# Transformer layer: two gated feed-forward blocks around eight-head causal attention

A Trainium2 kernel in raw Bass, and a series of changes to it. Each change is traced through the code, then its result is given.

The residual `h` stays in SBUF while a norm and gated feed-forward block, an eight-head attention block, a second norm and feed-forward block and a final norm pass over it. Each engine runs its own instruction stream, and only semaphores order the streams: SP loads, the scalar engine writes high halves of operands, Pool and the vector engine subtract to get low halves, and PE multiplies with three matmuls per product. The buffers `scratch` and `work` are reused across phases under different names. In each head, seven projection and transpose groups alternate between PSUM banks 7 and 6, then 18 slots pipeline 14 score steps with the first query projection in bank 6, the previous head's output groups in bank 7 and the next head's V projection. `grouped` counts groups that PE has finished and `evacuated` counts groups that the vector engine has read, both offset per head by `group_base`.

## The inputs

The reference program's inputs, by name, type and shape:

~~~text
x: float32 [1, 1024, 1024]
meta_tokens: float32 [16, 1024]
ffn1_norm: float32 [1, 1024]
ffn1_w_in: float32 [1, 1024, 5632]
ffn1_w_out: float32 [1, 2816, 1024]
mix_norm: float32 [1, 1024]
ffn2_norm: float32 [1, 1024]
ffn2_w_in: float32 [1, 1024, 5632]
ffn2_w_out: float32 [1, 2816, 1024]
sb_w_qkv: float32 [1, 1024, 3072]
sb_w_o: float32 [1, 1024, 1024]
diff_w_qkv: float32 [0, 1024, 3072]
diff_lambda: float32 [0, 4, 128]
diff_subln: float32 [0, 256]
diff_w_o: float32 [0, 1024, 1024]
swa_w_qkv: float32 [0, 1024, 1280]
swa_sinks: float32 [0, 16]
swa_w_o: float32 [0, 1024, 1024]
final_norm: float32 [1024]
~~~

## The kernel

This version passes the check below. Parts that the changes do not touch are left out, as marked.

~~~python
from contextlib import ExitStack
import concourse.bass as bass
from concourse import mybir
F32 = mybir.dt.float32
F32R = mybir.dt.float32r
ALU = mybir.AluOpType
ACT = mybir.ActivationFunctionType
P = 128
BANK = 512
FRAMES, META, D_MODEL = 1024, 16, 1024
TOKENS = FRAMES + META
KT = D_MODEL // P
D_FF = 2816
FF_PAIRS = D_FF // (2 * P)
HEADS = 8
EPS = 1e-5
Q_SCALE = float(P) ** -0.5
NEG = -1e30
ALL_CHUNKS = [(0, 348), (348, 348), (696, 344)]
FRAME_CHUNKS = [(0, BANK), (BANK, BANK)]
META_TILE = FRAMES // P
X_TILES = [range(0, 3), range(3, 6), range(6, META_TILE + 1)]
def attention_steps():
    steps = []
    for chunk in (1, 0):
        q_begin, q_end = chunk * BANK, (chunk + 1) * BANK
        for tile in range(q_end // P - 1, -1, -1):
            first = min(max(tile * P, q_begin), q_end - 2 * P)
            mask = None if tile * P < q_begin else P - (tile * P - first)
            steps.append((chunk, tile, first, q_end - first, mask))
        steps.append((chunk, META_TILE, q_begin, BANK, None))
    return steps
STEPS = attention_steps()
S = len(STEPS)
COMPLETIONS = sum(tile != META_TILE for _, tile, _, _, _ in STEPS)
LAST_OF_CHUNK = {chunk: max(t for t in range(S) if STEPS[t][0] == chunk) for chunk in (0, 1)}
SLOTS = S + 4
G_Q1, G_K, G_VT, G_O = 0, 1, 4, 7
O_GROUPS, V_GROUPS = 16, 3
Q0_BANK, O_BANK = 6, 7
VT_GROUPS = [(0, 4), (4, 8), (8, 9)]
V_SLOT = S + 1
OLD_GROUPS = V_GROUPS + G_O + V_GROUPS
GROUPS = G_O + O_GROUPS + V_GROUPS
def first_v_group(first):
    return G_O if first else G_O + O_GROUPS
def group_base(h):
    return V_GROUPS if isinstance(h, int) and h == 0 else GROUPS * h - (GROUPS - OLD_GROUPS)
GROUPS_BEFORE_LAST_O = GROUPS * HEADS - (GROUPS - OLD_GROUPS) - V_GROUPS
def bank_of(g):
    return 6 + (g + 1) % 2
def completions_before(t):
    return sum(STEPS[s][1] != META_TILE for s in range(t))
def wait(engine, semaphore, value):
    if isinstance(value, int) and value <= 0:
        return
    engine.wait_ge(semaphore, value)
def build(nc, x, meta, gains_in, w1_in, w1_out, w2_in, w2_out, w_qkv, w_o, g_final, out):
    ctx = ExitStack()
    with ctx:
        def sbuf(name, shape, dtype):
            return ctx.enter_context(nc.sbuf_tensor(name, shape, dtype))
        def sem(name):
            return ctx.enter_context(nc.semaphore(name))
        h = sbuf("h", [P, KT, TOKENS], F32)
        u_hi = sbuf("u_hi", [P, KT, TOKENS], F32R)
        u_lo = sbuf("u_lo", [P, KT, TOKENS], F32R)
        scratch = sbuf("scratch", [P, 8192], F32)
        work = sbuf("work", [P, 18720], F32R)
        tri = sbuf("tri", [P, P], F32R)
        tri_rest = sbuf("tri_rest", [P, P], F32R)
        ident_r = sbuf("ident_r", [P, P], F32R)
        mask = sbuf("mask", [P, 3 * P], F32R)
        ident = sbuf("ident", [P, P], F32)
        ones = sbuf("ones", [P, P], F32)
        gains = sbuf("gains", [P, 3, KT], F32)
        stats = sbuf("stats", [P, KT, 4], F32)
        eps = sbuf("eps", [P, 1], F32)
        psum = ctx.enter_context(nc.psum_tensor("psum", [P, 8, BANK], F32))
        def piece(arena, at, *dims):
            size = 1
            for n in dims:
                size *= n
            flat = arena[:, at:at + size]
            if len(dims) == 2:
                return flat.rearrange("p (a b) -> p a b", a=dims[0])
            if len(dims) == 3:
                return flat.rearrange("p (a b c) -> p a b c", a=dims[0], b=dims[1])
            return flat
        x_tiles = piece(scratch, 0, 4, D_MODEL)
        sq = piece(scratch, 4096, 3, BANK)
        rstd = piece(scratch, 5632, 2, BANK)
        un = piece(scratch, 6656, 3, BANK)
        stage_g = piece(scratch, 0, KT, 2 * P)
        stage_u = piece(scratch, 2048, KT, 2 * P)
        stage_d = piece(scratch, 4096, 2, D_MODEL)
        silu_g = piece(scratch, 6144, 2, BANK)
        hidden = piece(scratch, 7168, 2, BANK)
        stage_a = piece(scratch, 0, 2, D_MODEL)
        zs = piece(scratch, 2048, 4, BANK)
        sp = piece(scratch, 4096, 3, BANK)
        wf = piece(scratch, 5632, 2, BANK)
        v_t = piece(scratch, 6656, TOKENS)
        out_tiles = piece(scratch, 0, 4, D_MODEL)
        gain_row = piece(scratch, 4096, D_MODEL)
        square_out = piece(scratch, 6144, 2, BANK)
        wg = piece(work, 0, 2, KT, 2 * P)
        wu = piece(work, 4096, 2, KT, 2 * P)
# ... lines 109 to 137 left out
        grouped = sem("grouped")
        evacuated = sem("evacuated")
        q0_grouped = sem("q0_grouped")
        q0_evacuated = sem("q0_evacuated")
# ... lines 142 to 167 left out
        CONSTANTS = 8
        NORM_BANK = 3
        def attention_over(engine):
            engine.wait_ge(evacuated, GROUPS_BEFORE_LAST_O + O_GROUPS)
        def ffn_over(engine, n):
            chunks = len(ALL_CHUNKS) if n == 0 else len(FRAME_CHUNKS)
            engine.wait_ge(ffns[n]["added"], FF_PAIRS * chunks * KT)
        def norm_over(engine, n):
            engine.wait_ge(norms[n]["lo"], KT * (len(FRAME_CHUNKS) if n == 2 else len(ALL_CHUNKS)))
# ... lines 177 to 179 left out
            def load_x(t):
                rows = META if t == META_TILE else P
                src = meta[:, :] if t == META_TILE else x[t * P:(t + 1) * P, :]
                if t >= 4:
                    sp_eng.wait_ge(x_transposed, t - 3)
                sp_eng.dma_start(x_tiles[0:rows, t % 4, :], src).then_inc(x_loaded[t % 4], 16)
            def ffn_sources(n, i):
                w_in, w_out = (w1_in, w1_out) if n == 0 else (w2_in, w2_out)
                gate = w_in[:, bass.ds(i * (2 * P), 2 * P)].rearrange("(k p) f -> p k f", p=P)
                up = w_in[:, bass.ds((i + FF_PAIRS) * (2 * P), 2 * P)].rearrange("(k p) f -> p k f", p=P)
                down = w_out[bass.ds(i * (2 * P), 2 * P), :].rearrange("(t p) d -> p t d", p=P)
                return gate, up, down
            def ffn_rest(n):
                s = ffns[n]
                with sp_eng.Fori(1, FF_PAIRS) as i:
                    gate, up, down = ffn_sources(n, i)
                    sp_eng.wait_ge(s["g_split"], i)
                    sp_eng.dma_start(stage_g, gate).then_inc(s["g_loaded"], 16)
                    sp_eng.wait_ge(s["u_split"], i)
                    sp_eng.dma_start(stage_u, up).then_inc(s["u_loaded"], 16)
                    sp_eng.wait_ge(s["d_split"], i)
                    sp_eng.dma_start(stage_d, down).then_inc(s["d_loaded"], 16)
# ... lines 202 to 212 left out
            def load_a(unit, kind, head):
                slot = unit[0] % 2
                if kind == 3:
                    src = w_o[bass.ds(head * P, P), :]
                else:
                    src = w_qkv[:, bass.ds((head + kind * HEADS) * P, P)].rearrange("(k p) f -> p k f", p=P)
                dst = stage_a[:, slot, :]
                if kind != 3:
                    dst = dst.rearrange("p (k f) -> p k f", k=KT)
                wait(sp_eng, a_split, unit[0] - 1 + 4 * unit[1])
                sp_eng.dma_start(dst, src).then_inc(a_loaded[slot], 16)
# ... lines 224 to 249 left out
        def _(pool):
# ... lines 251 to 253 left out
            pool.wait_ge(const_set, 3)
            nc.gpsimd.affine_select(out=ident[:], in_=ident[:], compare_op=ALU.not_equal, fill=1.0, base=0,
                                    pattern=[[-1, P]], channel_multiplier=1).then_inc(const_set, 1)
            nc.gpsimd.affine_select(out=tri[:], in_=ones[:], compare_op=ALU.is_ge, fill=0.0, base=0,
                                    pattern=[[-1, P]], channel_multiplier=1).then_inc(const_set, 1)
            nc.gpsimd.affine_select(out=tri_rest[:], in_=ones[:], compare_op=ALU.is_gt, fill=0.0, base=0,
                                    pattern=[[1, P]], channel_multiplier=-1).then_inc(const_set, 1)
            nc.gpsimd.affine_select(out=mask[:], in_=h[:, 0, 0:3 * P], compare_op=ALU.is_gt, fill=NEG, base=-P,
                                    pattern=[[1, 3 * P]], channel_multiplier=-1).then_inc(const_set, 1)
            pool.wait_ge(const_set, 4)
# ... lines 264 to 266 left out
                def split_gate_up(turn):
                    pool.wait_ge(s["g_hi"], turn + 1)
                    nc.gpsimd.tensor_tensor(wg[:, 1], stage_g, wg[:, 0].bitcast(F32), ALU.subtract)\
                        .then_inc(s["g_split"], 1)
                    pool.wait_ge(s["u_hi"], turn + 1)
                    nc.gpsimd.tensor_tensor(wu[:, 1], stage_u, wu[:, 0].bitcast(F32), ALU.subtract)\
                        .then_inc(s["u_split"], 1)
                def split_down(turn):
                    pool.wait_ge(s["d_hi"], turn + 1)
                    nc.gpsimd.tensor_tensor(wd[:, 1], stage_d, wd[:, 0].bitcast(F32), ALU.subtract)\
                        .then_inc(s["d_split"], 1)
# ... lines 278 to 283 left out
            def split_weights(unit, kind):
                dst = (wq, w_kv, w_kv, wo)[kind]
                src = stage_a[:, unit[0] % 2, :]
                if kind != 3:
                    src = src.rearrange("p (k f) -> p k f", k=KT)
                pool.wait_ge(a_hi, unit[0] + 1 + 4 * unit[1])
                nc.gpsimd.tensor_tensor(dst[:, 1], src, dst[:, 0].bitcast(F32), ALU.subtract)\
                    .then_inc(a_split, 1)
            def head(hd, last):
                for s in range(SLOTS):
                    if s < S:
                        n, rows = STEPS[s][3], META if STEPS[s][1] == META_TILE else P
                        pool.wait_ge(sp_hi_done, S * hd + s + 1)
                        nc.gpsimd.tensor_tensor(sp_lo[0:rows, s % 2, 0:n], sp[0:rows, s % 3, 0:n],
                                                sp_hi[0:rows, s % 2, 0:n].bitcast(F32), ALU.subtract)\
                            .then_inc(sp_lo_done, 1)
                    if 2 <= s < S + 2:
                        t = s - 2
                        n, rows = STEPS[t][3], META if STEPS[t][1] == META_TILE else P
                        pool.wait_ge(w_hi_done, S * hd + t + 1)
                        nc.gpsimd.tensor_tensor(w_lo[0:rows, t % 2, 0:n], wf[0:rows, t % 2, 0:n],
                                                w_hi[0:rows, t % 2, 0:n].bitcast(F32), ALU.subtract)\
                            .then_inc(w_lo_done, 1)
                    if s == 5 and not last:
                        split_weights((3, hd), 2)
                    if s == 9 and not last:
                        split_weights((4, hd), 0)
                if last:
                    split_weights((3, hd), 3)
                else:
                    split_weights((5, hd), 3)
                    split_weights((6, hd), 1)
            split_weights((0, 0), 2)
            split_weights((1, 0), 0)
            split_weights((2, 0), 1)
            with pool.Fori(0, HEADS - 1) as hd:
                head(hd, last=False)
            head(HEADS - 1, last=True)
            ffn(1)
        @block.scalar
        def _(act):
            def take_high(c):
                for t in X_TILES[c]:
                    cols = META if t == META_TILE else P
                    act.wait_ge(x_transposed, t + 1)
                    src = psum[:, 6 * (t % 2) + 1, :].rearrange("p (k c) -> p k c", k=4)[:, :, 0:cols]
                    nc.scalar.activation(h[:, 4:8, t * P:t * P + cols], src, ACT.Copy).then_inc(h_high, 1)
                act.wait_ge(h_high, X_TILES[c][-1] + 1)
                act.wait_ge(h_low, X_TILES[c][-1] + 1)
            def norm(n, chunks, before_chunk, meanwhile):
                s = norms[n]
                def square(c, kt):
                    m, (at, cols) = c * KT + kt, chunks[c]
                    wait(act, s["summed"], m - 2)
                    nc.scalar.activation(sq[:, m % 3, 0:cols], h[:, kt, at:at + cols], ACT.Square)\
                        .then_inc(s["squared"], 1)
                def root(c):
                    cols = chunks[c][1]
                    act.wait_ge(s["summed"], KT * (c + 1))
                    if c >= 2:
                        act.wait_ge(s["un"], KT * (c - 1))
                    nc.scalar.activation(rstd[:, c % 2, 0:cols], psum[:, NORM_BANK + c, 0:cols], ACT.Sqrt,
                                         scale=1.0 / D_MODEL, bias=eps[:, 0:1]).then_inc(s["root"], 1)
                def hi(c, kt):
                    m, (at, cols) = c * KT + kt, chunks[c]
                    act.wait_ge(s["un"], m + 1)
                    nc.scalar.activation(u_hi[:, kt, at:at + cols], un[:, m % 3, 0:cols], ACT.Copy)\
                        .then_inc(s["hi"], 1)
                for c in (0, 1):
                    before_chunk(c)
                    for kt in range(KT):
                        square(c, kt)
                if n:
                    meanwhile()
                root(0)
                if len(chunks) > 2:
                    before_chunk(2)
                for kt in range(KT):
                    if len(chunks) > 2:
                        square(2, kt)
                    hi(0, kt)
                if not n:
                    meanwhile()
                for c in range(1, len(chunks)):
                    root(c)
                    for kt in range(KT):
                        hi(c, kt)
                norm_over(act, n)
            def split_gate_up(n, turn):
                s = ffns[n]
                act.wait_ge(s["g_loaded"], 16 * turn + 16)
                nc.scalar.activation(wg[:, 0], stage_g, ACT.Copy).then_inc(s["g_hi"], 1)
                act.wait_ge(s["u_loaded"], 16 * turn + 16)
                nc.scalar.activation(wu[:, 0], stage_u, ACT.Copy).then_inc(s["u_hi"], 1)
            def ffn(n, chunks):
                s = ffns[n]
                per_turn = 2 * len(chunks)
                def turn(i, last):
                    for c, (at, cols) in enumerate(chunks):
                        for ft in range(2):
                            m = 2 * c + ft
                            act.wait_ge(s["gate"], per_turn * i + m + 1)
                            nc.scalar.activation(silu_g[:, m % 2, 0:cols], psum[:, 2 * (m % 2), 0:cols], ACT.Silu)\
                                .then_inc(s["silu"], 1)
                            act.wait_ge(s["hidden"], per_turn * i + m + 1)
                            nc.scalar.activation(hid_hi[:, ft, at:at + cols], hidden[:, m % 2, 0:cols], ACT.Copy)\
                                .then_inc(s["hid_hi"], 1)
                            if m == 0:
                                act.wait_ge(s["d_loaded"], 16 * i + 16)
                                nc.scalar.activation(wd[:, 0], stage_d, ACT.Copy).then_inc(s["d_hi"], 1)
                    if not last:
                        split_gate_up(n, i + 1)
                with act.Fori(0, FF_PAIRS - 1) as i:
                    turn(i, last=False)
                turn(FF_PAIRS - 1, last=True)
            act.wait_ge(eps_set, 1)
            norm(0, ALL_CHUNKS, take_high, lambda: split_gate_up(0, 0))
            ffn(0, ALL_CHUNKS)
            def split_weights(unit, kind):
                dst = (wq, w_kv, w_kv, wo)[kind]
                index = unit[0] + 4 * unit[1]
                src = stage_a[:, unit[0] % 2, :]
                if kind != 3:
                    src = src.rearrange("p (k f) -> p k f", k=KT)
                act.wait_ge(a_loaded[unit[0] % 2], 16 * (unit[0] // 2 + 1) + 32 * unit[1])
                nc.scalar.activation(dst[:, 0], src, ACT.Copy).then_inc(a_hi, 1)
            def head(hd, first, last):
                base = group_base(hd)
                def group_ready(g):
                    act.wait_ge(grouped, base + g + 1)
                act.wait_ge(grouped, base)
                split_weights((2, 0) if first else (6, hd - 1), 1)
                group_ready(G_Q1)
                nc.scalar.activation(q[:, 0, BANK:], psum[:, bank_of(G_Q1), :], ACT.Copy, scale=Q_SCALE)\
                    .then_inc(proj_hi, 1)
                for c, (at, cols) in enumerate(ALL_CHUNKS):
                    group_ready(G_K + c)
                    nc.scalar.activation(k[:, 0, at:at + cols], psum[:, bank_of(G_K + c), 0:cols], ACT.Copy)\
                        .then_inc(proj_hi, 1)
                for c, (t0, t1) in enumerate(VT_GROUPS):
                    rows = META if t0 == META_TILE else P
                    group_ready(G_VT + c)
                    src = psum[0:rows, bank_of(G_VT + c), 0:(t1 - t0) * P].rearrange("p (t d) -> p t d", d=P)
                    nc.scalar.activation(v[0:rows, 0, t0:t1, :], src, ACT.Copy).then_inc(proj_hi, 1)
                for s in range(SLOTS):
                    if s < S:
                        _, tile, _, n, _ = STEPS[s]
                        rows = META if tile == META_TILE else P
                        z, z_sb, e = psum[0:rows, s % 2, 0:n], zs[0:rows, s % 4, 0:n], sp[0:rows, s % 3, 0:n]
                        act.wait_ge(scored, S * hd + s + 1)
                        wait(act, w_done, S * hd + (s - 3 if s >= 4 else 0))
                        nc.scalar.activation(z_sb, z, ACT.Copy).then_inc(z_read, 1)
                        wait(act, sp_lo_done, S * hd + (s - 2 if s >= 3 else 0))
                        nc.scalar.activation(e, z, ACT.Abs).then_inc(z_read, 1)
# ... lines 438 to 448 left out
                    if s == KT - 1:
                        act.wait_ge(q0_grouped, hd + 1)
                        nc.scalar.activation(q[:, 0, 0:BANK], psum[:, Q0_BANK, :], ACT.Copy, scale=Q_SCALE)\
                            .then_inc(proj_hi, 1)
                    if s == 5 and not last:
                        split_weights((3, hd), 2)
                    if s == 9 and not last:
                        split_weights((4, hd), 0)
                    for chunk, slot in ((1, LAST_OF_CHUNK[1] + 5), (0, SLOTS - 1)):
                        if s == slot:
                            act.wait_ge(weighed, S * hd + LAST_OF_CHUNK[chunk] + 1)
                            nc.scalar.activation(o[:, 0, chunk * BANK:(chunk + 1) * BANK], psum[:, 4 + chunk, :],
                                                 ACT.Copy).then_inc(o_hi_done, 1)
                if not first:
                    group_ready(G_O + O_GROUPS - 1)
                split_weights((3, hd) if last else (5, hd), 3)
            def split_first_weights():
                split_weights((0, 0), 2)
                split_weights((1, 0), 0)
# ... lines 468 to 489 left out
        def _(dve):
# ... lines 491 to 498 left out
                def lo(c, kt):
                    m, (at, cols) = c * KT + kt, chunks[c]
                    dve.wait_ge(s["hi"], m + 1)
                    nc.vector.tensor_tensor(u_lo[:, kt, at:at + cols], un[:, m % 3, 0:cols],
                                            u_hi[:, kt, at:at + cols].bitcast(F32), ALU.subtract)\
                        .then_inc(s["lo"], 1)
# ... lines 505 to 543 left out
            def take_v(c, groups_before):
                at, cols = ALL_CHUNKS[c]
                dve.wait_ge(grouped, groups_before + c + 1)
                nc.vector.tensor_copy(v_t[:, at:at + cols], psum[:, bank_of(G_O + c), 0:cols]).then_inc(evacuated, 1)
            def head(hd, first, last):
                base = group_base(hd)
                def group_ready(g):
                    dve.wait_ge(grouped, base + g + 1)
                def lo(dst, src, hi, scale=None, freed=evacuated):
                    if scale is None:
                        done = nc.vector.tensor_tensor(dst, src, hi.bitcast(F32), ALU.subtract)
                    else:
                        done = nc.vector.scalar_tensor_tensor(out=dst, in0=src, scalar=scale, in1=hi.bitcast(F32),
                                                              op0=ALU.mult, op1=ALU.subtract)
                    done.then_inc(freed, 1)
# ... lines 559 to 563 left out
                for c, (t0, t1) in enumerate(VT_GROUPS):
                    rows = META if t0 == META_TILE else P
                    dve.wait_ge(proj_hi, 8 * hd + 5 + c)
                    src = psum[0:rows, bank_of(G_VT + c), 0:(t1 - t0) * P].rearrange("p (t d) -> p t d", d=P)
                    lo(v[0:rows, 1, t0:t1, :], src, v[0:rows, 0, t0:t1, :])
                for s in range(SLOTS):
# ... lines 570 to 597 left out
                    if s == KT - 1:
                        dve.wait_ge(proj_hi, 8 * hd + 8)
                        lo(q[:, 1, 0:BANK], psum[:, Q0_BANK, :], q[:, 0, 0:BANK], Q_SCALE, q0_evacuated)
                    if s < O_GROUPS and not first:
                        group_ready(G_O + s)
                        add_output(s, O_BANK)
                    if V_SLOT <= s < V_SLOT + V_GROUPS and not last:
                        take_v(s - V_SLOT, base + first_v_group(first))
                    for chunk, slot in ((1, LAST_OF_CHUNK[1] + 5), (0, SLOTS - 1)):
                        if s == slot:
# ... lines 608 to 611 left out
            def add_output(g, bank):
                dt, chunk = g % KT, 1 - g // KT
                cols = slice(chunk * BANK, (chunk + 1) * BANK)
                nc.vector.tensor_tensor(h[:, dt, cols], psum[:, bank, :], h[:, dt, cols], ALU.add)\
                    .then_inc(evacuated, 1)
            dve.wait_ge(gains_loaded, 16)
            dve.wait_ge(h_low, META_TILE + 1)
# ... lines 619 to 636 left out
            def scale_rows(t):
                if t >= 4:
                    dve.wait_ge(out_stored[t % 4], 16 * (t // 4))
                dve.wait_ge(out_rstd, t + 1)
                for half in range(2):
                    cols = slice(half * BANK, (half + 1) * BANK)
                    nc.vector.scalar_tensor_tensor(out=out_tiles[:, t % 4, cols], in0=psum[:, (2 * t + half) % 8, :],
                                                   scalar=stats[:, t, 3:4], in1=gain_row[:, cols],
                                                   op0=ALU.mult, op1=ALU.mult).then_inc(out_scaled, 1)
# ... lines 646 to 655 left out
        def _(pe):
            def product(dst, w_halves, x_halves, start, stop):
                (wh, wl), (xh, xl) = w_halves, x_halves
                nc.tensor.matmul(dst, wh, xh, start=start, stop=False, skip_group_check=True)
                nc.tensor.matmul(dst, wh, xl, start=False, stop=False, skip_group_check=True)
                return nc.tensor.matmul(dst, wl, xh, start=False, stop=stop, skip_group_check=True)
            def transpose_x(c):
                for t in X_TILES[c]:
                    rows = META if t == META_TILE else P
                    pe.wait_ge(x_loaded[t % 4], 16 * (t // 4 + 1))
                    if t >= 2:
                        pe.wait_ge(h_low, t - 1)
                        pe.wait_ge(h_high, t - 1)
                    for kt in range(KT):
                        dst = psum[:, 6 * (t % 2) + kt // 4, (kt % 4) * P:(kt % 4) * P + rows]
                        last = nc.tensor.transpose(dst, x_tiles[0:rows, t % 4, kt * P:(kt + 1) * P],
                                                   ident[0:rows, 0:rows])
                    last.then_inc(x_transposed, 1)
            def norm(n, chunks):
                s = norms[n]
                for c, (_, cols) in enumerate(chunks):
                    if n == 0:
                        transpose_x(c)
                    for kt in range(KT):
                        m = c * KT + kt
                        pe.wait_ge(s["squared"], m + 1)
                        nc.tensor.matmul(psum[:, NORM_BANK + c, 0:cols], ones[:], sq[:, m % 3, 0:cols],
                                         start=kt == 0, stop=kt == KT - 1).then_inc(s["summed"], 1)
# ... lines 684 to 687 left out
                    for c, (at, cols) in enumerate(chunks):
                        pe.wait_ge(norms[n * 2]["lo"], KT * (c + 1))
                        for ft in range(2):
                            m = 2 * c + ft
                            if m >= 2:
                                pe.wait_ge(s["hidden"], per_turn * i + m - 1)
                            for w, split, done, bank in ((wg, "g_split", "gate", 0), (wu, "u_split", "up", 1)):
                                if m == 0:
                                    pe.wait_ge(s[split], i + 1)
                                f = slice(ft * P, (ft + 1) * P)
                                for kt in range(KT):
                                    last = product(psum[:, 2 * (m % 2) + bank, 0:cols],
                                                   (w[:, 0, kt, f], w[:, 1, kt, f]),
                                                   (u_hi[:, kt, at:at + cols], u_lo[:, kt, at:at + cols]),
                                                   start=kt == 0, stop=kt == KT - 1)
                                last.then_inc(s[done], 1)
                    pe.wait_ge(s["d_split"], i + 1)
                    for c, (at, cols) in enumerate(chunks):
                        pe.wait_ge(s["hid_lo"], per_turn * i + 2 * c + 2)
                        for dt in range(KT):
                            m = c * KT + dt
                            if m >= 4:
                                pe.wait_ge(s["added"], adds * i + m - 3)
                            d = slice(dt * P, (dt + 1) * P)
                            for ft in range(2):
                                last = product(psum[:, 4 + m % 4, 0:cols], (wd[:, 0, ft, d], wd[:, 1, ft, d]),
                                               (hid_hi[:, ft, at:at + cols], hid_lo[:, ft, at:at + cols]),
                                               start=ft == 0, stop=ft == 1)
                            last.then_inc(s["down"], 1)
            def output_group(g, bank):
                dt, chunk = g % KT, 1 - g // KT
                cols, d = slice(chunk * BANK, (chunk + 1) * BANK), slice(dt * P, (dt + 1) * P)
                product(psum[:, bank, :], (wo[:, 0, d], wo[:, 1, d]),
                        (o[:, 0, cols], o[:, 1, cols]), start=True, stop=True).then_inc(grouped, 1)
            def project(bank, w, at, cols, kts, done):
                for kt in kts:
                    last = product(psum[:, bank, 0:cols], (w[:, 0, kt, :], w[:, 1, kt, :]),
                                   (u_hi[:, kt, at:at + cols], u_lo[:, kt, at:at + cols]),
                                   start=kt == 0, stop=kt == KT - 1)
                if kts[-1] == KT - 1:
                    last.then_inc(done, 1)
            def project_v(c):
                project(bank_of(G_O + c), w_kv, *ALL_CHUNKS[c], range(KT), grouped)
            def head(hd, first, last):
                base = group_base(hd)
                def bank_free(g):
                    pe.wait_ge(evacuated, base + g - 1)
                units = 4 * hd
                bank_free(G_Q1)
                pe.wait_ge(a_split, 2 if first else units + 1)
                project(bank_of(G_Q1), wq, BANK, BANK, range(KT), grouped)
                pe.wait_ge(a_split, units + 3)
                for c, (at, cols) in enumerate(ALL_CHUNKS):
                    bank_free(G_K + c)
                    project(bank_of(G_K + c), w_kv, at, cols, range(KT), grouped)
                for c, (t0, t1) in enumerate(VT_GROUPS):
                    bank_free(G_VT + c)
                    for t in range(t0, t1):
                        rows = META if t == META_TILE else P
                        dst = psum[0:rows, bank_of(G_VT + c), (t - t0) * P:(t - t0 + 1) * P]
                        done = nc.tensor.transpose(dst, v_t[:, t * P:t * P + rows], ident[:])
                    done.then_inc(grouped, 1)
                def score(t):
                    _, tile, at, n, mask_at = STEPS[t]
                    rows = META if tile == META_TILE else P
                    keys = slice(tile * P, tile * P + rows)
                    if t == 0:
                        pe.wait_ge(evacuated, base + G_VT)
                    if t == LAST_OF_CHUNK[1] + 1:
                        pe.wait_ge(q0_evacuated, hd + 1)
                    if t >= 2:
                        pe.wait_ge(z_read, 2 * (S * hd + t - 1))
                    dst = psum[0:rows, t % 2, 0:n]
                    last = product(dst, (k[:, 0, keys], k[:, 1, keys]), (q[:, 0, at:at + n], q[:, 1, at:at + n]),
                                   start=True, stop=mask_at is None)
                    if mask_at is not None:
                        last = nc.tensor.matmul(psum[:, t % 2, 0:2 * P], ident_r[:], mask[:, mask_at:mask_at + 2 * P],
                                                start=False, stop=True, skip_group_check=True)
                    last.then_inc(scored, 1)
                def running_sum(t, triangle, start, stop):
                    chunk, tile, at, n, _ = STEPS[t]
                    rows = META if tile == META_TILE else P
                    at -= chunk * BANK
                    dst = psum[:, 2 + chunk, at:at + n]
                    nc.tensor.matmul(dst, triangle[0:rows, :], sp_hi[0:rows, t % 2, 0:n],
                                     start=start, stop=False, skip_group_check=True)
                    return nc.tensor.matmul(dst, triangle[0:rows, :], sp_lo[0:rows, t % 2, 0:n],
                                            start=False, stop=stop, skip_group_check=True)
                def weigh(t):
                    chunk, tile, at, n, _ = STEPS[t]
                    rows = META if tile == META_TILE else P
                    at -= chunk * BANK
                    start = t == 0 or STEPS[t - 1][0] != chunk
                    if t == 0:
                        pe.wait_ge(evacuated, base + G_O)
                    if start:
                        wait(pe, o_lo_done, 2 * hd - chunk)
                    pe.wait_ge(w_lo_done, S * hd + t + 1)
                    product(psum[:, 4 + chunk, at:at + n], (v[0:rows, 0, tile, :], v[0:rows, 1, tile, :]),
                            (w_hi[0:rows, t % 2, 0:n], w_lo[0:rows, t % 2, 0:n]),
                            start=start, stop=tile == META_TILE).then_inc(weighed, 1)
                for s in range(SLOTS):
                    if s < S:
                        score(s)
                    if s < KT:
                        if s == 0:
                            pe.wait_ge(evacuated, base + G_VT + 2)
                        project(Q0_BANK, wq, 0, BANK, range(s, s + 1), q0_grouped)
                    t = s - 2
                    if 0 <= t < S:
                        start = t == 0 or STEPS[t - 1][0] != STEPS[t][0]
                        pe.wait_ge(sp_lo_done, S * hd + t + 1)
                        running_sum(t, tri, start, STEPS[t][1] == META_TILE).then_inc(summed, 1)
                    if 0 <= s - 4 < S:
                        weigh(s - 4)
                    if s < O_GROUPS and not first:
                        if s == 0:
                            pe.wait_ge(a_split, units + 2)
                            pe.wait_ge(o_lo_done, 2 * hd)
                        pe.wait_ge(evacuated, base + G_O + s)
                        output_group(s, O_BANK)
                    if 0 <= t < S and STEPS[t][1] != META_TILE:
                        pe.wait_ge(logw_done, S * hd + t + 1)
                        running_sum(t, tri_rest, False, False).then_inc(completed, 1)
                    if V_SLOT <= s < V_SLOT + V_GROUPS and not last:
                        if s == V_SLOT:
                            pe.wait_ge(a_split, units + 4)
                            pe.wait_ge(q0_evacuated, hd + 1)
                        bank_free(first_v_group(first) + s - V_SLOT)
                        project_v(s - V_SLOT)
            pe.wait_ge(const_set, CONSTANTS)
            norm(0, ALL_CHUNKS)
            ffn(0, ALL_CHUNKS)
            norm(1, ALL_CHUNKS)
            pe.wait_ge(a_split, 1)
            for c in range(V_GROUPS):
                pe.wait_ge(norms[1]["lo"], KT * (c + 1))
                wait(pe, evacuated, c - 1)
                project_v(c)
            head(0, first=True, last=False)
            with pe.Fori(1, HEADS - 1) as hd:
                head(hd, first=False, last=False)
            head(HEADS - 1, first=False, last=True)
            pe.wait_ge(a_split, 4 * HEADS)
            pe.wait_ge(o_lo_done, 2 * HEADS)
            for g in range(O_GROUPS):
                pe.wait_ge(evacuated, GROUPS_BEFORE_LAST_O + (g - 1 if g else 0))
                output_group(g, 6 + g % 2)
            norm(2, FRAME_CHUNKS)
            ffn(1, FRAME_CHUNKS)
            ffn_over(pe, 1)
            for t in range(FRAMES // P):
                if t >= 4:
                    pe.wait_ge(out_scaled, 2 * (t - 3))
                for kt in range(KT):
                    last = nc.tensor.transpose(psum[:, (2 * t + kt // 4) % 8, (kt % 4) * P:(kt % 4 + 1) * P],
                                               h[:, kt, t * P:(t + 1) * P], ident[:])
                    if kt % 4 == 3:
                        last.then_inc(out_transposed, 1)
def kernel(**inputs):
    import numpy as np
    import concourse.bacc as bacc
    from concourse.bass_utils import run_bass_kernel_spmd
    nc = bacc.Bacc("TRN2", target_bir_lowering=False, num_devices=1)
    gains = np.stack([np.asarray(inputs[name][0]).reshape(KT, P).T for name in ("ffn1_norm", "mix_norm", "ffn2_norm")],
                     axis=1)
    arrays = {
        "x": inputs["x"][0], "meta": inputs["meta_tokens"],
        "gains": gains, "w1_in": inputs["ffn1_w_in"][0], "w1_out": inputs["ffn1_w_out"][0],
        "w2_in": inputs["ffn2_w_in"][0], "w2_out": inputs["ffn2_w_out"][0],
        "w_qkv": inputs["sb_w_qkv"][0], "w_o": inputs["sb_w_o"][0], "g_final": inputs["final_norm"],
    }
    arrays = {name + "_dram": np.ascontiguousarray(a) for name, a in arrays.items()}
    args = [nc.dram_tensor(name, a.shape, mybir.dt.from_np(a.dtype), kind="ExternalInput").ap()
            for name, a in arrays.items()]
    out = nc.dram_tensor("out_dram", (FRAMES, D_MODEL), F32, kind="ExternalOutput").ap()
    build(nc, *args, out)
    r = run_bass_kernel_spmd(nc, [arrays], core_ids=[0])
    return r.results[0]["out_dram"].reshape(1, FRAMES, D_MODEL)
~~~

## The check

Each version is built for the chip and then run in the instruction-level simulator with its race detector on. The run must end, and the outputs must be finite and agree with the reference within bounds. A version can fail by a data race (a PSUM bank conflict among them), a semaphore race, a deadlock, NaN or inf, wrong values, a read of memory that it has not written, or a refusal by the build. The simulator fills memory that was never written with NaN and refuses most reads of bytes that still belong to an earlier tile.

## Change 1, to the kernel above

~~~diff
--- before.py
+++ after.py
@@ -362,12 +362,12 @@
                     if len(chunks) > 2:
                         square(2, kt)
                     hi(0, kt)
-                if not n:
-                    meanwhile()
                 for c in range(1, len(chunks)):
                     root(c)
                     for kt in range(KT):
                         hi(c, kt)
+                    if c == 1:
+                        meanwhile()
                 norm_over(act, n)
             def split_gate_up(n, turn):
                 s = ffns[n]
~~~

In the scalar engine's `norm`, the change removes the `if not n:` call of `meanwhile()` before the loop over later chunks and adds a call after chunk 1's `hi` loop. Two things are to be checked: whether the first norm's later `split_gate_up` holds up no engine it depends on, and whether each `norm` calls `meanwhile()` exactly once, so that `a_hi` and `g_hi` match their waits.

Norm 0 now reaches `split_gate_up(0, 0)` after `hi(1, 7)`, and it waits for `g_loaded` and `u_loaded` at 16, raised by SP's loads. `stage_g` and `stage_u` overlay `x_tiles`, whose last transposes need `h_high`; `take_high(2)` in `before_chunk(2)` precedes the call. PE issues all its norm sums before `pe.wait_ge(s[split], i + 1)`. The later split holds up no engine it depends on.

`if n:` with its `meanwhile()` remains, so norm 1 runs `split_first_weights` before `root(0)` and again after chunk 1. The first run's first split raises `a_hi` to 1, Pool splits unit 0 and raises `a_split` to 1. `load_a` for unit (2, 0) awaits `unit[0] - 1 + 4 * unit[1]`, which is 1, and then overwrites slot 0 of `stage_a`, taking `a_loaded[0]` from 16 to 32.

The second `split_weights((0, 0), 2)` reads slot 0 after waiting only for 16, so that read and the load are unordered. The same instruction also rewrites `w_kv[:, 0]` without awaiting its readers and raises `a_hi` too far; its source is read before either.

Verdict: it fails with a data race.

Result: the version failed with a data race.

~~~text
RaceCondition: Single-core race (core 0)
READ(scratch) without proper synchronization with prior op WRITE(scratch) that updates a_loaded0 to 32, but this READ only waited on a_loaded0 >= 16. The prior op is SDMA packets on HWDGE queue of SP (qSPDynamicHW) engines 0,1,2,3,4,5,6,7,8,9,10,11,12,13,14,15 (#45 on engine 0).
Prior Instruction I-103 :  SP DMACopy wait:S[a_split]>=1 out=[dt.float32@scratch_set:[[8192, 128], [128, 8], [1, 128]]] in=[dt.float32@w_qkv_dram_set+1024:[[3072, 128], [393216, 8], [1, 128]]] queue=qSPDynamicHW mode=Copy oob_is_err=True cce_op=AluOpType.bypass single_packet=False ant_dge_precooked=True  update:S[a_loaded0]+=16
[cut]
~~~

## Change 2, to the kernel above

~~~diff
--- before.py
+++ after.py
@@ -353,8 +353,6 @@
                     before_chunk(c)
                     for kt in range(KT):
                         square(c, kt)
-                if n:
-                    meanwhile()
                 root(0)
                 if len(chunks) > 2:
                     before_chunk(2)
@@ -362,12 +360,12 @@
                     if len(chunks) > 2:
                         square(2, kt)
                     hi(0, kt)
-                if not n:
-                    meanwhile()
                 for c in range(1, len(chunks)):
                     root(c)
                     for kt in range(KT):
                         hi(c, kt)
+                    if c == 1:
+                        meanwhile()
                 norm_over(act, n)
             def split_gate_up(n, turn):
                 s = ffns[n]
~~~

In the scalar engine's `norm`, the change removes both conditional calls of `meanwhile()` and adds one call after chunk 1's `hi` loop. Two things are to be checked: whether that call is reached exactly once with `ALL_CHUNKS` and with `FRAME_CHUNKS`, keeping the counts of `g_hi`, `u_hi` and `a_hi`, and whether no engine needs the splits to finish work that this engine awaits before them.

`range(1, len(chunks))` gives 1 and 2 with `ALL_CHUNKS` and 1 with `FRAME_CHUNKS`, and `if c == 1:` now guards the only `meanwhile()`. Each norm calls it once. Norm 0's split raises `g_hi` and `u_hi` to 1, Pool's `turn + 1` for turn 0. `split_first_weights` raises `a_hi` to 1 and 2, and head 0's `split_weights((2, 0)` call makes 3, the values `a_hi, unit[0] + 1 + 4 * unit[1]` asks for units 0, 1 and 2.

Before the call the scalar engine awaits `x_transposed`, `summed` and `un`. PE issues the transposes and every `ones[:]` matmul of a norm before `pe.wait_ge(s[split], i + 1)` or `pe.wait_ge(a_split, 1)`, so these sums need no split. `sq`, `rstd` and `un` fill `scratch` from 4096 to 8191, while `stage_g`, `stage_u` and `stage_a` lie below 4096, so a stage awaiting its split withholds no norm buffer. `x_tiles` do share that lower range, but `take_high(2)` precedes the call. Moved later on its own engine, the call keeps every wait that stood before it.

Verdict: it passes the check.

Result: the version passed the check.

## Change 3, to the kernel above

~~~diff
--- before.py
+++ after.py
@@ -751,8 +751,8 @@
                     _, tile, at, n, mask_at = STEPS[t]
                     rows = META if tile == META_TILE else P
                     keys = slice(tile * P, tile * P + rows)
-                    if t == 0:
-                        pe.wait_ge(evacuated, base + G_VT)
+                    if t < 2:
+                        pe.wait_ge(evacuated, base + G_O - 1 + t)
                     if t == LAST_OF_CHUNK[1] + 1:
                         pe.wait_ge(q0_evacuated, hd + 1)
                     if t >= 2:
~~~

The change makes `score(0)` wait for `evacuated` at `base + G_O - 1` instead of `base + G_VT`, and makes `score(1)` wait for `base + G_O`. Two things are to be checked: whether the vector engine can raise `evacuated` to those counts without first needing a score that PE holds back, and whether the new counts still cover every `q` and `k` half that `score` reads.

`G_O` is 7, so `score(0)` now awaits `base + 6` and `score(1)` awaits `base + 7`. Those counts come from the vector engine's three `VT_GROUPS` subtracts, groups 4 to 6, which precede its slot loop. Each awaits `proj_hi` at `8 * hd + 5 + c`, raised by the scalar engine's `v` copies, also before its slot loop. The copies await `grouped`, raised by PE's transposes, which PE issues before slot 0. Their own `bank_free(G_VT + c)` asks for no more than `base + 5`. No link in this chain needs a score, so both waits are met.

`score` reads both halves of `k` and `q`. Steps 0 to 8 belong to chunk 1 and use query columns from 512 up, group 0, with keys from groups 1 to 3. Those four subtracts bring `evacuated` to `base + 4`, and the vector engine's queue is in order, so 6 and 7 imply 4. Later steps follow both waits in PE's stream. From step 9 the lower query columns are needed, and `pe.wait_ge(q0_evacuated, hd + 1)` still stands there.

Verdict: it passes the check.

Result: the version passed the check.
